# A change to a kernel

A Trainium2 kernel in Tile. Each change is traced through the code before it is run; then its result is given, and at the end why.

## The inputs

From the reference program:

~~~python
D_MODEL = 1024
BATCH = 1
SEQ = 256
DEPTH = 2
N_A_LAYERS = DEPTH // 2
N_B_LAYERS = DEPTH - N_A_LAYERS
POOL_WINDOWS = (2, 4, 8, 16)
N_POOL_GROUPS = len(POOL_WINDOWS)
POOL_GROUP = D_MODEL // N_POOL_GROUPS
HEAD_DIM = 128
N_HEADS = D_MODEL // HEAD_DIM
MOBA_BLOCK = 256
MOBA_TOPK = 3
Q_CHUNK = 64
D_FF = ((8 * D_MODEL // 3 + 255) // 256) * 256
ROPE_THETA = 10000.0
EPS = 1e-6
N_SUBLAYERS = 3
N_MOD = 3 * N_SUBLAYERS
MACARON_WEIGHT = 0.5
DEPTH_2 = 1
CHUNK = 64
Q_BLOCK = 128
SSM_WIDTH = 1024
SSM_GROUP = 16
SSM_GROUPS = SSM_WIDTH // SSM_GROUP
SSM_STATE = 64
DT_MIN = 1e-3
DT_MAX = 1e-1
MLA_HEADS = 16
QK_NOPE = 64
QK_ROPE = 32
V_HEAD = 64
Q_LORA = 256
KV_LORA = 256
MLA_WIDTH = MLA_HEADS * V_HEAD
ROPE_BASE = 10000.0
IN_SPLITS = (SSM_WIDTH, SSM_WIDTH, Q_LORA, KV_LORA, QK_ROPE, MLA_WIDTH, D_MODEL, D_MODEL)
IN_WIDTH = sum(IN_SPLITS)
_drawn_inputs = setup_inputs
def setup_inputs(seed=0):
    out = dict(first_inputs(seed))
    for name, value in second_inputs(seed + 1).items():
        if name != "x":
            out[name + "_2"] = value
    return out
def setup_inputs(seed=0):
    import zlib
    import numpy as np
    out = dict(_drawn_inputs(seed))
    spreads = {}
    factors = {'kv_norm': 5.585,
     'k_norm': 8.0,
     'q_norm': 8.0,
     'b_ada_2': 5.838,
     'g_pre_2': 8.0,
     'ssm_log_dt_2': 31.88,
     'ssm_a_re_2': 64.0,
     'ssm_a_im_2': 24.328,
     'ssm_b_re_2': 36.48,
     'ssm_b_im_2': 36.208,
     'ssm_c_re_2': 35.024,
     'ssm_c_im_2': 37.456,
     'b_glu_2': 64.0,
     'g_q_norm_2': 8.0,
     'g_kv_norm_2': 8.0,
     'g_post_2': 64.0}
    for name, (base, spread) in spreads.items():
        noise = np.random.default_rng([zlib.crc32(name.encode()), seed]).standard_normal(out[name].shape)
        drawn = base * np.exp(spread * noise) if base else spread * noise
        out[name] = __import__('jax').numpy.asarray(drawn.astype(out[name].dtype))
    for name, factor in factors.items():
        out[name] = (out[name] * factor).astype(out[name].dtype)
    return out
~~~

## The kernel

This version passes the check below. Parts that the changes do not touch are left out, as marked.

~~~python
from collections import deque
from contextlib import ExitStack
import numpy as np
import concourse.bass as bass
import concourse.tile as tile
from concourse import mybir
F32 = mybir.dt.float32
F32R = mybir.dt.float32r
BF = mybir.dt.bfloat16
I32 = mybir.dt.int32
AF = mybir.ActivationFunctionType
OP = mybir.AluOpType
PSUM = bass.MemoryType.PSUM
D = 1024
T = 256
KB = 8
FF = 2816
FB = 22
# ... lines 19 to 24 stand in the diff
def lead(l, f):
    return 3 if (l, f) == (0, 0) else 2
def _tiles_a(w, order=None):
    k, n = w.shape
    return w.reshape(k // 128, 128, n // 128, 128).transpose(2, 0, 1, 3)
def _pack(blocks):
    b = blocks.reshape(-1, 8, 128, 128)
    return np.ascontiguousarray(b.transpose(0, 2, 1, 3)).reshape(-1, 128, 1024)
def _pack_a(w):
    return _pack(_tiles_a(w).reshape(-1, 128, 128))
def _pack_b(w, width):
    k, n = w.shape
    t = w.reshape(k // 128, 128, n // width, width // 128, 128).transpose(2, 0, 3, 1, 4)
    return _pack(t.reshape(-1, 128, 128))
def _cols(v):
    return np.asarray(v).reshape(-1, 128).T
NADA = 184
ADA_PAIR = [m * 8 + k for k in range(8) for m in (0, 1)]
# ... lines 43 to 51 stand in the diff
def prepare(I):
    I = {k: np.asarray(v) for k, v in I.items()}
    A = {}
    A["xT"] = np.ascontiguousarray(I["x"][0].T.reshape(8, 128, T).transpose(1, 0, 2))
    A["c1"] = I["c"].reshape(1, D)
    A["c2"] = I["c_2"].reshape(1, D)
    rows, bias = [], []
    for l in range(2):
        wt = np.ascontiguousarray(I["ada_w"][l].T).reshape(72, 128, D)
        bt = I["ada_b"][l].reshape(72, 128)
        rows.append(wt[ADA_LAYER])
        bias.append(bt[ADA_LAYER])
        if l == 0:
            rows.append(np.ascontiguousarray(I["kv_ada_w"].T).reshape(16, 128, D))
            bias.append(I["kv_ada_b"].reshape(16, 128))
    rows.append(np.ascontiguousarray(I["w_ada_2"][0].T).reshape(24, 128, D))
    bias.append(I["b_ada_2"][0].reshape(24, 128))
    rows = np.concatenate(rows, 0).reshape(NADA, 128, D)
    A["ada"] = np.stack([np.ascontiguousarray(rows[j].reshape(128, 8, 128).transpose(2, 1, 0)).reshape(128, D)
                         if j in ON_PE else rows[j] for j in ADA_SEQ], 0)
    A["cc"] = np.ascontiguousarray(np.stack([_cols(I["c"][0]), _cols(I["c_2"][0])], 1))
    A["adab"] = np.ascontiguousarray(np.concatenate(bias, 0).T)
    A["cols"] = np.ascontiguousarray(np.concatenate(
        [_cols(I["norm_g"]), _cols(I["kv_norm"]), _cols(I["g_pre_2"]), _cols(I["g_post_2"]),
         _cols(I["pool_scale"]), _cols(I["b_glu_2"]), _cols(I["g_q_norm_2"]), _cols(I["g_kv_norm_2"])], 1))
    for l in range(2):
        for f in range(2):
            w = I["ffn_w_in"][l, f].reshape(8, 128, 2, FB, 128).transpose(3, 0, 2, 1, 4)
            n = lead(l, f)
            A[f"win{l}{f}"] = _pack(np.concatenate(
                [w[:n].transpose(1, 0, 2, 3, 4).reshape(-1, 128, 128), w[n:].reshape(-1, 128, 128)], 0))
            A[f"wout{l}{f}"] = _pack_a(I["ffn_w_out"][l, f])
    pw = I["pool_w"][0].reshape(4, 2, 128, 2, 128).transpose(0, 1, 3, 2, 4)
    A["wpool"] = _pack(np.ascontiguousarray(pw).reshape(-1, 128, 128))
    A["wkv"] = _pack_b(I["w_kv"], 512)
    A["wq"] = _pack_b(I["w_q"][0], 512)
    A["wo"] = _pack_a(I["w_o"][0])
    A["kqg"] = np.concatenate([I["k_norm"].reshape(1, 128), I["q_norm"].reshape(1, 128)], 1)
# ... lines 90 to 107 left out
    A["w2"] = np.concatenate(
# ... lines 109 to 113 left out
    A["pos"] = I["positions_2"].reshape(1, T)
# ... lines 115 to 120 left out
    A["ssv"] = np.ascontiguousarray(np.stack(
# ... lines 122 to 124 left out
    A["ssbc"] = np.ascontiguousarray(bc.reshape(128, 4, 16, 2, 16).transpose(2, 0, 1, 3, 4))
    dsk = I["ssm_d_2"][0].reshape(16, 4, 16).transpose(1, 2, 0)
    A["ssd"] = np.ascontiguousarray(np.concatenate([dsk, dsk], 1)).reshape(128, 16)
    f = np.float32
    A["k_ident"] = np.eye(128, dtype=f)
    q, k = np.arange(128)[:, None], np.arange(128)[None]
    A["k_mask"] = np.stack([np.where(k <= q, 0, -1e30), np.where(k // 64 <= q // 64, 0, -1e30)], 1).astype(f)
    A["k_fold"] = (((q - k) % 32 == 0) & (q >= 64) & (k >= 64)).astype(f)
# ... lines 133 to 136 left out
    A["k_rope"] = np.stack([np.concatenate([cs, cs], 1), np.concatenate([sn, -sn], 1)], 0).astype(f) \
# ... lines 138 to 141 left out
    A["k_freq"] = np.stack([inv2[r], sg], 1).astype(f)
    pm = np.zeros((128, 4, 384), f)
    for gi, w in enumerate((2, 4, 8, 16)):
# ... lines 145 to 150 left out
    A["k_pool"] = pm
    A["k_eye16"] = (np.arange(128)[:, None] % 16 == np.arange(16)[None]).astype(f)
    return A
def flat(ap):
    return ap.rearrange("p a b -> p (a b)")
class Stream:
    def __init__(self, nc, raw, hl, sched, depth, ahead):
        self.nc, self.raw, self.hl, self.sched = nc, raw, hl, sched
        self.depth, self.ahead = depth, ahead
        self.tiles, self.split_t = {}, {}
        self.nd = self.ns = self.nh = 0
    def dma(self, upto):
        while self.nd < min(upto, len(self.sched)):
            src, i = self.sched[self.nd]
            t = self.raw.tile([128, 8, 128], F32, name="wraw")
            self.nc.sync.dma_start(flat(t), src[i])
            self.tiles[self.nd] = t
            self.nd += 1
    def split(self, upto):
        while self.ns < min(upto, len(self.sched)):
            self.dma(self.ns + 1)
            raw = self.tiles.pop(self.ns)
            hi = self.hl.tile([128, 8, 128], F32R, name="whi")
            lo = self.hl.tile([128, 8, 128], F32R, name="wlo")
            self.nc.scalar.copy(hi, raw)
            self.nc.vector.tensor_sub(lo, raw, hi.bitcast(F32))
            self.split_t[self.ns] = (hi, lo)
            self.ns += 1
            self.dma(self.ns + self.depth)
    def next(self, hold=False):
        if not hold:
            self.split(self.nh + self.ahead)
        r = self.split_t.pop(self.nh)
        self.nh += 1
        if self.nh >= 6 and self.ahead < HLB - 1:
            self.ahead += 1
            self.depth = RAWB
        return r
class Kernel:
    def __init__(self, nc, tc, h, ctx, dbg=None):
        self.nc, self.tc, self.h, self.ctx = nc, tc, h, ctx
        self.dbg = dbg or {}
        self.bg = deque()
# ... lines 194 to 199 stand in the diff
    def pool(self, name, bufs=1, **kw):
        return self.ctx.enter_context(self.tc.tile_pool(name=name, bufs=bufs, **kw))
    def ps(self, tag):
        return self.psum.tile([128, 512], F32, name="ps" + tag, tag="ps" + tag)
    def plan(self, items, halves, skip=0):
        self.drain()
        self.bg.extend(items)
        self.rate = len(items) / max(1, halves)
        self.credit = -self.rate * skip
    def tick(self):
        self.credit += self.rate
        while self.bg and self.credit >= 1.0:
            self.credit -= 1.0
            self.bg.popleft()()
    def drain(self):
        while self.bg:
            self.bg.popleft()()
        if self.last >= 0 and self.last + 1 < NADA and ADA_SEQ[self.last + 1] in ON_PE:
            for x in range(1, 4):
# ... lines 219 to 236 stand in the diff
        mm(out, hi[:, b], ah, start=first, stop=False)
        mm(out, lo[:, b], ah, start=False, stop=False)
        mm(out, hi[:, b], al, start=False, stop=last)
    def mm3b(self, out, ah, al, whi, wlo, first, last):
        mm = self.nc.tensor.matmul
        mm(out, ah, whi, start=first, stop=False)
        mm(out, ah, wlo, start=False, stop=False)
        mm(out, al, whi, start=False, stop=last)
    def gemv_dma(self, i):
        if i < NADA and i not in self.graw:
            t = self.gpool.tile([128, D], F32, name="graw")
            self.nc.sync.dma_start(t, self.h["ada"][i])
# ... lines 249 to 255 stand in the diff
        if j >= 160 and not self.c2_in:
            self.c2_in = True
            self.nc.sync.dma_start(self.cb, self.h["c2"].to_broadcast([128, D]))
        junk = self.jpool.tile([128, D], BF, name="junk")
# ... lines 260 to 275 stand in the diff
            for i in range(n):
                nc.scalar.copy(self.grow[32 * i:32 * i + 1], ps[32 * i:32 * i + 1, :128])
            self.defer(fin3)
        def fin3():
            nc.tensor.transpose(ps[:, 256:384], self.grow, self.ident)
            nc.vector.tensor_copy(self.modc[:, js[0]:js[0] + n], ps[:, 256:256 + 32 * n:32])
            self.done.update(js)
        return mm, fin, fin3
    def gemvs(self, a, b):
        return [lambda j=j: self.gemv(j) for j in range(a, b) if j not in ON_PE]
    def need(self, a):
        for j in range(*a.indices(NADA)):
            while j not in self.done:
                self.bg.popleft()()
    def mod_ap(self, l, m):
        base = {0: 0, 1: 88, "kv": 72, "p2": 160}[l]
        if l in (0, 1) and m < 2:
            return slice(base + m, base + 16, 2)
        return slice(base + 8 * m, base + 8 * m + 8)
    def gains(self, l, ms, mc, gcol):
        V = self.nc.vector
        g = self.small.tile([128, 2, 8], F32, name="gain")
        a = self.mod_ap(l, mc)
        self.need(a)
        self.need(self.mod_ap(l, ms))
        V.scalar_tensor_tensor(g[:, 0], self.modc[:, a], 1.0, self.adab[:, a], op0=OP.add, op1=OP.add)
        V.scalar_tensor_tensor(g[:, 0], self.cols[:, gcol:gcol + 8], 32.0, g[:, 0], op0=OP.mult, op1=OP.mult)
        a = self.mod_ap(l, ms)
        V.tensor_add(g[:, 1], self.modc[:, a], self.adab[:, a])
# ... lines 305 to 311 stand in the diff
        if w is not None:
            V.tensor_scalar_mul(g, g, w)
        return g
    def st_begin(self, n):
        self.st_n, self.st_i = n, 0
        self.st_acc = [self.tmp.tile([128, T], F32, name="stacc", bufs=1)]
        self.st_last = self.tmp.tile([128, T], F32, name="stlast", bufs=1)
    def st_add(self, src, eng=None, late=None):
        nc = self.nc
        i, n = self.st_i, self.st_n
        self.st_i += 1
        if i == n - 1:
            nc.scalar.activation(self.st_last, src, AF.Square)
        elif i == 0:
            nc.scalar.activation(self.st_acc[0], src, AF.Square)
        elif late is not None and len(self.st_acc) == 1:
            self.st_acc.append(self.tmp.tile([128, T], F32, name="rbs", bufs=1))
            nc.scalar.activation(self.st_acc[1], src, AF.Square)
        else:
            sq = self.tmp.tile([128, T], F32, name="stsq", bufs=2)
            nc.scalar.activation(sq, src, AF.Square)
            acc = self.st_acc[late is not None]
            if late is not None:
                late.append(lambda: nc.vector.tensor_add(acc, acc, sq))
            else:
                (eng or nc.gpsimd).tensor_add(acc, acc, sq)
    def st_half(self, dim, gap=None):
        nc = self.nc
        self.gap = self.gemv_pe(gap) if gap else None
        if gap:
            self.gap[0](0, 3)
        self.st_ps = self.ps("C")
        n = len(self.st_acc) + 1
        for i, acc in enumerate(self.st_acc):
# ... lines 346 to 349 left out
    def st_finish(self):
        nc = self.nc
        ps = self.st_ps
        m = self.small.tile([128, 2], F32, name="stm")
# ... lines 354 to 357 left out
        nc.vector.reduce_sum(m, ps[:, 0:2 * n].rearrange("p (a b) -> p a b", a=2), axis=mybir.AxisListType.X)
        nc.vector.tensor_scalar_add(m, m, self.st_dim * EPS)
        r = self.small.tile([128, 2], F32, name="strs")
        nc.gpsimd.tensor_tensor(r, m, self.mhalf[:, 0:2], op=OP.pow)
        if self.gap:
            self.gap[0](3, 6)
            self.more()
        for th in range(2):
            nc.tensor.transpose(ps[:, 256 + th * 128:256 + (th + 1) * 128],
                                r[:, th:th + 1].to_broadcast([128, 128]), self.ident)
        if self.gap:
            self.gap[0](6, 8)
        return ps[:, 256:]
    def mod_a(self, rb, g, hi, kb):
        nc = self.nc
        hr = self.tmp.tile([128, T], F32, name="hraw", bufs=2)
        nc.vector.scalar_tensor_tensor(hr, self.X[:, kb], g[:, 0, kb:kb + 1], rb, op0=OP.mult, op1=OP.mult)
        nc.scalar.activation(hi[:, kb], hr, AF.Identity, bias=g[:, 1, kb:kb + 1])
        return hr
    def mod_b(self, hr, g, hi, lo, kb):
        self.nc.vector.scalar_tensor_tensor(lo[:, kb], hr, g[:, 1, kb:kb + 1], hi[:, kb].bitcast(F32),
                                            op0=OP.add, op1=OP.subtract)
    def modulated(self, rb, g, hi, lo):
        prev = None
        for kb in range(KB):
            hr = self.mod_a(rb, g, hi, kb)
            if kb == 2 and self.gap:
                self.gap[1]()
                self.gap = None
            if prev:
                self.mod_b(*prev)
            prev = (hr, g, hi, lo, kb)
        self.mod_b(*prev)
    def newh(self):
        hi = self.hpool.tile([128, KB, T], F32R, name="hhi")
        lo = self.hpool.tile([128, KB, T], F32R, name="hlo")
        return hi, lo
    def update(self, kb, ps, g, eng=None, late=None):
        self.nc.vector.scalar_tensor_tensor(self.X[:, kb], ps, g[:, kb:kb + 1], self.X[:, kb],
                                            op0=OP.mult, op1=OP.add)
        self.st_add(self.X[:, kb], eng, late)
    def ffn(self, hh, hl, gate_fn, n0, gap, pre, feed=None):
        nc = self.nc
        with self.tc.tile_pool(name="ffn", bufs=1) as fp:
            shi = fp.tile([128, FB, T], F32R, name="shi")
            slo = fp.tile([128, FB, T], F32R, name="slo")
            def act(i, pg, pu):
                sg = self.tmp.tile([128, T], F32, name="sg", bufs=2)
                nc.scalar.activation(sg, pg[:, :T], AF.Silu)
# ... lines 407 to 413 stand in the diff
            for k in range(KB):
                if feed:
                    feed(k)
                for i in range(n0):
                    for x in range(2):
                        if b % 8 == 0:
                            hi, lo = self.next()
                        self.mm3(pp[i][x][:, :T], hi, lo, b % 8, hh[:, k], hl[:, k], k == 0, k == 7)
                        b += 1
# ... lines 423 to 436 stand in the diff
            for n in range(KB):
                if n == KB - 2:
                    self.drain()
                p = self.ps("AB"[n % 2])
                for k in range(FB):
                    b = n * FB + k
                    if b % 8 == 0:
                        hi, lo = self.next(b >= 168)
                    self.mm3(p[:, :T], hi, lo, b % 8, shi[:, k], slo[:, k], k == 0, k == FB - 1)
                self.defer(self.update, n, p[:, :T], g)
            self.pre = pre()
            self.flush()
            self.st_half(D, gap)
    def proj_a(self, ah, al, evac, kb=KB, tiles=8, tags="AB", T_=T):
        hi = lo = None
        for n in range(tiles):
            p = self.ps(tags[n % len(tags)])
            for k in range(kb):
                b = n * kb + k
                if b % 8 == 0:
                    hi, lo = self.next()
                self.mm3(p[:, :T_], hi, lo, b % 8, ah[:, k], al[:, k], k == 0, k == kb - 1)
            evac(n, p[:, :T_])
    def pool_mixer(self, hh, hl, gate_fn, pre):
        nc = self.nc
        with self.tc.tile_pool(name="poolm", bufs=1) as pp:
            pm = pp.tile([128, 4, 384], F32, name="pm")
            nc.gpsimd.dma_start(pm, self.h["k_pool"])
            z = pp.tile([128, 2, D], F32, name="pz")
            for pr in range(2):
                hi, lo = self.next(True)
                for g2 in range(2):
                    gi = 2 * pr + g2
                    p = self.ps("AB"[g2])
                    for th in range(2):
                        for k in range(2):
                            kb = 2 * gi + k
                            w = (g2 * 2 + k) * 2
                            t = slice(th * 128, th * 128 + 128)
                            self.mm3b(p[:, th * 256:(th + 1) * 256], hh[:, kb, t], hl[:, kb, t],
                                      flat(hi[:, w:w + 2]), flat(lo[:, w:w + 2]), k == 0, k == 1)
# ... lines 478 to 480 left out
            self.st_begin(KB)
            late = []
            for n in range(KB):
# ... lines 484 to 488 left out
                prev, late = late, []
                self.update(n, p[:, :T], g, None, late if n % 2 else None)
                for f in prev:
                    f()
            self.pre = pre()
            self.st_half(D, "gpool")
    def qk_chunk(self, p, nch, th, ssq, kind):
        nc, V = self.nc, self.nc.vector
# ... lines 497 to 503 left out
        nc.gpsimd.tensor_tensor(s, s, self.mhalf[:, 0:4], op=OP.pow)
# ... lines 505 to 513 left out
        V.tensor_mul(m1, p3, tb[:, 0, th:th + 1, :].to_broadcast([128, 4, 128]))
        V.tensor_mul(m2, p3, tb[:, 1, th:th + 1, :].to_broadcast([128, 4, 128]))
# ... lines 516 to 525 left out
    def proj_b(self, ah, al, ncs, evac, kb=KB):
        hi = lo = None
        for nch in range(ncs):
            pp = [self.ps("A"), self.ps("B")]
            for k in range(kb):
                if (nch * kb + k) % 2 == 0:
                    hi, lo = self.next()
                w = ((nch * kb + k) % 2) * 4
                for th in range(2):
                    t = slice(th * 128, th * 128 + 128)
                    self.mm3b(pp[th], ah[:, k, t], al[:, k, t], flat(hi[:, w:w + 4]),
                              flat(lo[:, w:w + 4]), k == 0, k == kb - 1)
            evac(nch, pp)
    def rope_table(self, i, kind, w):
        nc, V = self.nc, self.nc.vector
# ... lines 541 to 543 left out
        nc.sync.dma_start(gb, self.h["kqg"][:, i * 128:(i + 1) * 128].to_broadcast([128, 128]))
        for a in range(2):
            V.scalar_tensor_tensor(t[:, a], t[:, a], w, gb[:, None, :].to_broadcast([128, 2, 128]),
                                   op0=OP.mult, op1=OP.mult)
        self.ropeT = {kind: t}
    def kv_project(self, hh, hl):
        nc = self.nc
        with self.tc.tile_pool(name="kvt", bufs=1) as self.ap:
# ... lines 552 to 554 left out
            def evac(nch, pp):
                while pend:
                    pend.pop(0)()
                if nch < 2:
                    for th in range(2):
                        m1 = self.qk_chunk(pp[th], nch, th, ssq, "k")
                        pend.append(lambda m1=m1, nch=nch, th=th: self.qk_transpose(m1, self.KT, nch, th))
                else:
                    for th in range(2):
                        nc.scalar.copy(self.VV[:, th, (nch - 2) * 512:(nch - 1) * 512], pp[th])
            self.proj_b(hh, hl, 4, evac)
    def attention(self, hh, hl, gate_fn, pre):
        nc, V = self.nc, self.nc.vector
        with self.tc.tile_pool(name="attn", bufs=1) as self.ap:
# ... lines 569 to 574 left out
            def evac(nch, pp):
                while pend:
                    pend.pop(0)()
                for th in range(2):
                    m1 = self.qk_chunk(pp[th], nch, th, rq, "q")
                    pend.append(lambda m1=m1, nch=nch, th=th: self.qk_transpose(m1, QT, nch, th))
            self.proj_b(hh, hl, 2, evac)
            while pend:
                pend.pop(0)()
            P, PT = {}, {}
            def s1(h):
                ps = self.ps("A")
                P[h] = self.softmax(ps, QT[:, h], self.KT[:, h], 0,
# ... lines 588 to 590 left out
            def s3(h):
                pt = PT.pop(h)
                po = self.ps("D")
                d = slice(h * 128, h * 128 + 128)
                nc.tensor.matmul(po[:, :256], self.VV[:, 0, d], pt[:, :256], start=True, stop=False)
                nc.tensor.matmul(po[:, 128:256], self.VV[:, 1, d], pt[:, 256:], start=False, stop=True)
                nc.scalar.copy(oh[:, h], po[:, :T])
                V.tensor_sub(ol[:, h], po[:, :T], oh[:, h].bitcast(F32))
            for it in range(10):
# ... lines 600 to 603 left out
                if it in (2, 5):
                    mm, fin, fin3 = self.gemv_pe("att0" if it == 2 else "att1")
                    mm(0, 8)
                if 0 <= it - 2 < 8:
                    s3(it - 2)
                if it in (3, 6):
                    fin()
                    self.pending.clear()
# ... lines 612 to 615 left out
            self.st_begin(KB)
# ... lines 617 to 620 left out
            self.st_half(D, "g11")
    def softmax(self, ps, q, k, which, scale, scales):
        nc, V = self.nc, self.nc.vector
# ... lines 624 to 628 left out
        mx = self.small.tile([128, 6], F32, name="smx", bufs=4)
        V.reduce_max(mx[:, 0:1], ps[:, 0:128], axis=mybir.AxisListType.X)
        V.reduce_max(mx[:, 1:2], ps[:, 128:384], axis=mybir.AxisListType.X)
        if scales is None:
            V.tensor_scalar_mul(mx[:, 2:4], mx[:, 0:2], -scale(0))
        else:
            V.scalar_tensor_tensor(mx[:, 2:4], mx[:, 0:2], -1.0, scales, op0=OP.mult, op1=OP.mult)
# ... lines 636 to 643 left out
    def p_transpose(self, p):
        nc = self.nc
        pt = self.ps("B")
# ... lines 647 to 651 left out
    def setup(self):
        nc, h = self.nc, self.h
        self.psum = self.pool("psum", bufs=2, space=PSUM)
        const = self.pool("const")
        self.small = self.pool("small", bufs=3)
        self.tmp = self.pool("tmp", bufs=2)
        self.xpool = self.pool("xp")
        self.hpool = self.pool("hp")
        self.wraw = self.pool("wraw", bufs=RAWB)
        self.whl = self.pool("whl", bufs=HLB)
        self.last = -1
        self.done, self.graw, self.c2_in = set(), {}, False
        def load(name, shape):
            t = const.tile(shape, F32, name=name)
            nc.sync.dma_start(t, h[name])
            return t
        self.X = self.xpool.tile([128, KB, T], F32, name="X")
        self.modc = const.tile([128, NADA], F32, name="modc")
        self.load = load
        self.const = const
    def phase1(self):
        nc, h = self.nc, self.h
        const, load = self.const, self.load
        w = []
        for l in range(2):
            w += self.wsched(f"win{l}0", 44) + self.wsched(f"wout{l}0", 22)
            w += self.wsched("wpool", 2) if l == 0 else self.wsched("wq", 8) + self.wsched("wo", 8)
            w += self.wsched(f"win{l}1", 44) + self.wsched(f"wout{l}1", 22)
            if l == 0:
                w += self.wsched("wkv", 16)
        w += self.wsched("w2", 93)
        self.ws = Stream(nc, self.wraw, self.whl, w, RAWB, HLB - 1)
        with ExitStack() as p1:
            self.gpool = p1.enter_context(self.tc.tile_pool(name="gemv", bufs=3))
# ... lines 686 to 702 stand in the diff
            nc.gpsimd.memset(self.grow, 0.0)
            self.mhalf = const.tile([128, 64], F32, name="mhalf")
            nc.vector.memset(self.mhalf, -0.5)
            self.identb = const.tile([128, 128], BF, name="identb")
            self.maskb = const.tile([128, 2, 128], BF, name="maskb")
# ... lines 708 to 743 stand in the diff
                g = self.gate(0, 5, None)
                nc.vector.tensor_mul(g, g, self.cols[:, 72:80])
                return g
            for l in range(2):
                base = 88 * l
                if l == 0:
                    hh, hl = h0
                else:
                    hh, hl = self.newh()
                    g = self.gains(l, 0, 1, 24 * l)
                    self.modulated(rb_next, g, hh, hl)
                if l == 0:
                    self.plan(self.gemvs(16, 64), 55, 6)
                else:
                    self.plan(self.merge(self.gemvs(base + 16, base + 48), ssm[2]), 60, 3)
                self.ffn(hh, hl, half_gate(l, 2), lead(l, 0), f"g{l}0",
                         lambda: self.gains(l, 3, 4, 24 * l + 8), feed if l == 0 else None)
                self.dump(f"d_x{l}0", self.X)
# ... lines 762 to 768 left out
                else:
                    self.attention(hh, hl, lambda: self.gate(1, 5, None), pre)
                self.dump(f"d_x{l}1", self.X)
# ... lines 772 to 775 left out
                self.ffn(hh, hl, half_gate(l, 8), lead(l, 1), "g01" if l == 0 else None,
                         lambda: self.gains("kv", 0, 1, 48) if l == 0 else self.gains("p2", 0, 1, 56))
                self.dump(f"d_x{l}2", self.X)
                self.drain()
                if l == 0:
# ... lines 781 to 789 left out
                    self.dump("d_KT", self.KT)
                    self.dump("d_VV", self.VV)
    @staticmethod
    def merge(a, b):
        out, ia, ib = [], 0, 0
        while ia < len(a) or ib < len(b):
            if ib >= len(b) or (ia < len(a) and ia * len(b) <= ib * len(a)):
                out.append(a[ia])
                ia += 1
            else:
                out.append(b[ib])
                ib += 1
        return out
    def vround(self, out, x, w):
        V = self.nc.vector
        V.tensor_scalar(out, x, w, MAGIC, op0=OP.mult, op1=OP.add)
        V.tensor_scalar_add(out, out, -MAGIC)
    def vexp(self, out, x, pool):
        V = self.nc.vector
        sh = list(x.shape)
# ... lines 810 to 814 left out
        V.scalar_tensor_tensor(r, k, -0.693359375, x, op0=OP.mult, op1=OP.add)
        V.scalar_tensor_tensor(r, k, 2.12194440e-4, r, op0=OP.mult, op1=OP.add)
        V.tensor_scalar(k, k, -127.0, 128.0, op0=OP.max, op1=OP.min)
        V.tensor_scalar(pi, k, 127.0, 8388608.0, op0=OP.add, op1=OP.mult)
        V.tensor_scalar_mul(p, r, 1.0 / 5040)
        for f in (720, 120, 24, 6, 2, 1):
            V.scalar_tensor_tensor(p, p, 1.0 / f, r, op0=OP.add, op1=OP.mult)
        V.scalar_tensor_tensor(out, p, 1.0, pi.bitcast(F32), op0=OP.add, op1=OP.mult)
    def vreduce(self, out, x, pool):
        V = self.nc.vector
        k = pool.tile(list(x.shape), F32, name="ek%d" % x.shape[-1], bufs=1)
        self.vround(k, x, 0.15915494309189535)
        V.scalar_tensor_tensor(out, k, -6.28125, x, op0=OP.mult, op1=OP.add)
        V.scalar_tensor_tensor(out, k, -TWO_PI_B, out, op0=OP.mult, op1=OP.add)
        V.scalar_tensor_tensor(out, k, -TWO_PI_C, out, op0=OP.mult, op1=OP.add)
        V.tensor_scalar(out, out, -3.1415925, 3.1415925, op0=OP.max, op1=OP.min)
    def vabs(self, out, x):
        self.nc.vector.scalar_tensor_tensor(out, x, -1.0, x, op0=OP.mult, op1=OP.max)
    def p2_consts(self):
        const = self.const
        self.CS = const.tile([128, T], F32, name="CS")
        self.PW = const.tile([128, 2, 8, 32], F32, name="PW")
        self.PR = const.tile([128, 2, 9, 32], F32, name="PR")
        self.A8 = const.tile([128, 3, 32], F32, name="A8")
        self.Fc = const.tile([128, 2, 32], F32, name="Fc")
        self.halfpi = const.tile([128, 1], F32, name="halfpi")
# ... lines 841 to 845 left out
    def ssm_items(self):
        nc, V, S, h = self.nc, self.nc.vector, self.nc.scalar, self.h
# ... lines 848 to 850 left out
        add = items.append
        def load0():
# ... lines 853 to 855 left out
            V.tensor_copy(flat(self.maskb), mk)
# ... lines 857 to 865 left out
            nc.sync.dma_start(st["pi"], h["pos"].to_broadcast([128, T]))
        add(load0)
# ... lines 868 to 935 left out
        for f in (par1, par2, par3, pos1, pos2, par4, par5):
            add(f)
        for i in range(1, 8, 2):
            add(lambda i=i: powers(i, min(i + 2, 8)))
        add(par6)
# ... lines 941 to 945 left out
        def bbar(b):
# ... lines 947 to 949 left out
            f = [self.Fc[:, x, 2 * b:2 * b + 2, None].to_broadcast([128, 2, 16]) for x in range(2)]
# ... lines 951 to 959 left out
        def cprod(out, x0, x1, pw, b, n, part, neg):
            p = slice(2 * b, 2 * b + 2)
            P = [pw[:, x, :, p].rearrange("p t q -> p q t")[:, :, :, None].to_broadcast([128, 2, n, 16])
                 for x in range(2)]
            X = [x[:, :, None, :].to_broadcast([128, 2, n, 16]) for x in (x0, x1)]
            m = [sp.tile([128, 2, 9, 16], F32, name="cm%d" % x, bufs=1)[:, :, :n] for x in range(2)]
            if part == 0:
                V.tensor_mul(m[0], X[0], P[0])
                V.tensor_mul(m[1], X[1], P[1])
                V.tensor_sub(out, m[0], m[1])
            else:
                V.tensor_mul(m[0], X[0], P[1])
                V.tensor_mul(m[1], X[1], P[0])
                if neg:
                    V.scalar_tensor_tensor(out, m[0], -1.0, m[1], op0=OP.mult, op1=OP.subtract)
# ... lines 975 to 999 left out
        def rmat(b):
# ... lines 1001 to 1011 left out
            V.scalar_tensor_tensor(o[:, :16], st["e16"], st["sd"][:, b:b + 1], ps[:, :16], op0=OP.mult, op1=OP.add)
            nc.sync.dma_start(self.Rd[:, b].rearrange("p j x -> j p x"), o)
        for b in range(17):
            if b < 16:
                for f in (lambda b=b: bbar(b), lambda b=b: ctab(b, 0), lambda b=b: ctab(b, 1),
                          lambda b=b: gtab(b, 0), lambda b=b: gtab(b, 1)):
                    add(f)
            if b:
                add(lambda b=b: gtrans(b - 1))
                add(lambda b=b: rmat(b - 1))
# ... lines 1022 to 1024 left out
    def hilo(self, hi, lo, src, w=None):
        S, V = self.nc.scalar, self.nc.vector
        if w is None:
            S.copy(hi, src)
            V.tensor_sub(lo, src, hi.bitcast(F32))
        else:
            S.activation(hi, src, AF.Copy, scale=w)
            V.scalar_tensor_tensor(lo, src, w, hi.bitcast(F32), op0=OP.mult, op1=OP.subtract)
    def phase2(self):
        nc, V, S, h = self.nc, self.nc.vector, self.nc.scalar, self.h
        pool = self.pool
        pp = pool("p2")
        glat = self.small.tile([128, 4], F32, name="glat")
        V.tensor_scalar_mul(glat, self.cols[:, 96:100], 16.0)
        hb = self.small.tile([128, 8], F32, name="hb")
        V.tensor_scalar_mul(hb, self.cols[:, 88:96], 0.5)
# ... lines 1041 to 1046 left out
        MM = pp.tile([128, KB, T], F32, name="MM")
        yh = pp.tile([128, KB, T], F32R, name="yh")
        yl = pp.tile([128, KB, T], F32R, name="yl")
# ... lines 1050 to 1070 left out
        for k in range(KB):
            for i in range(5):
                if b % 8 == 0:
                    hi, lo = self.next()
                self.mm3(pl[i][:, :T], hi, lo, b % 8, hh[:, k], hl[:, k], k == 0, k == KB - 1)
# ... lines 1076 to 1080 left out
        for i, src in enumerate((hh, hl)):
            t = sv.tile([128, KB, 2, 128], F32R, name="hp%d" % i, bufs=1)
# ... lines 1083 to 1088 left out
            hp.append(t)
        def latent(i):
            st = {}
            def one():
                self.st_begin(2)
                self.st_add(lat[:, 2 * i])
                self.st_add(lat[:, 2 * i + 1])
            def two():
                self.st_half(256)
            def three():
                rb = self.st_finish()
                for n in (2 * i, 2 * i + 1):
                    t = self.tmp.tile([128, T], F32, name="hraw", bufs=2)
                    V.scalar_tensor_tensor(t, lat[:, n], glat[:, n:n + 1], rb, op0=OP.mult, op1=OP.mult)
# ... lines 1103 to 1114 left out
        def v_mm(ch):
            pv = self.ps("D")
# ... lines 1117 to 1129 left out
        for q in range(4):
            pa = [self.ps("A"), self.ps("B")]
            for half in range(2):
# ... lines 1133 to 1135 left out
                for kk in range(4):
                    k = half * 4 + kk
                    for x in range(2):
                        self.mm3b(pa[x][:, :256], hp[0][:, k, x], hp[1][:, k, x], flat(hi[:, 2 * kk:2 * kk + 2]),
                                  flat(lo[:, 2 * kk:2 * kk + 2]), k == 0, k == 7)
            self.defer(u_evac, q, pa)
        self.flush()
# ... lines 1143 to 1146 left out
        with self.tc.tile_pool(name="mla", bufs=1) as self.ap:
            m = [self.ap.tile([128, 2, 32], F32, name="rm%d" % i, bufs=2) for i in range(2)]
            ar = self.A8[:, 0:1].to_broadcast([128, 2, 32])
# ... lines 1150 to 1159 left out
        zz = pb_.tile([128, KB, T], F32, name="zzs")
        tg = pb_.tile([128, KB, T], F32, name="tgs")
        ghi, glo = yh, yl
        with self.tc.tile_pool(name="ssy", bufs=2) as sy:
            TT, HH = {}, {}
            def thload(ch):
# ... lines 1166 to 1168 left out
                nc.gpsimd.memset(flat(tt), 0.0)
# ... lines 1170 to 1176 left out
            def br_evac(n, p):
                V.scalar_tensor_tensor(MM[:, n], MM[:, n], 1.0, p, op0=OP.add, op1=OP.mult)
            self.proj_a(yh, yl, br_evac, tags="CD")
            self.dump("d_MM", MM)
            def zs_evac(n, p):
                t = self.tmp.tile([128, T], F32, name="sg", bufs=2)
                S.activation(t, p, AF.Tanh, scale=0.5)
                V.scalar_tensor_tensor(zz[:, n], t, 1.0, p, op0=OP.add, op1=OP.mult)
            YF = sy.tile([128, KB, T], F32, name="YF", bufs=1)
            Y = {}
            def y_mm(ch):
# ... lines 1188 to 1190 left out
                py = self.ps("A")
# ... lines 1192 to 1208 left out
            def y_tr(ih):
                for t4 in range(2):
                    pt = self.ps("B")
# ... lines 1212 to 1222 left out
            def gelu(i):
# ... lines 1224 to 1227 left out
                V.tensor_scalar(a, a, 0.044715, 1.0, op0=OP.mult, op1=OP.add)
                V.tensor_mul(a, a, y)
                S.activation(b, a, AF.Tanh, scale=0.7978845608028654)
                V.scalar_tensor_tensor(a, b, 1.0, y, op0=OP.add, op1=OP.mult)
# ... lines 1232 to 1240 left out
        for n in range(KB):
            pa, pb = self.ps("A"), self.ps("B")
            for p in (pa, pb):
                hi, lo = self.next()
                for k in range(KB):
                    self.mm3(p[:, :T], hi, lo, k, ghi[:, k], glo[:, k], k == 0, k == 7)
            t = self.tmp.tile([128, T], F32, name="sg", bufs=2)
            r = self.tmp.tile([128, T], F32, name="sf", bufs=2)
            S.activation(t, pb[:, :T], AF.Tanh, bias=hb[:, n:n + 1], scale=0.5)
            V.scalar_tensor_tensor(t, t, 1.0, zz[:, n], op0=OP.add, op1=OP.mult)
            V.scalar_tensor_tensor(r, pa[:, :T], self.cols[:, 80 + n:81 + n], t, op0=OP.add, op1=OP.mult)
            self.hilo(rh[:, n], rl[:, n], r, 0.25)
        pc_ = self.pool("p2c")
        mh = pc_.tile([128, KB, T], F32R, name="mh")
        ml = pc_.tile([128, KB, T], F32R, name="ml")
        def brs_evac(n, p):
            t = self.tmp.tile([128, T], F32, name="sg", bufs=2)
            V.scalar_tensor_tensor(t, tg[:, n], 1.0, p, op0=OP.add, op1=OP.mult)
# ... lines 1259 to 1262 left out
        gpost = self.gate("p2", 2, None)
        V.scalar_tensor_tensor(gpost, gpost, -1.0, self.cols[:, 64:72], op0=OP.add, op1=OP.mult)
        V.tensor_scalar_mul(gpost, gpost, 32.0)
        O = zz
        self.st_begin(KB)
        def out_evac(n, p):
            S.activation(O[:, n], p, AF.Copy, scale=gpost[:, n:n + 1])
            self.st_add(p)
        self.proj_a(mh, ml, out_evac, tags="AB")
        self.st_half(D)
        rb = self.st_finish()
        for n in range(KB):
            V.tensor_mul(O[:, n], O[:, n], rb)
            (nc.gpsimd if n % 2 else V).tensor_add(O[:, n], O[:, n], self.X[:, n])
            if n % 2:
                nc.sync.dma_start(h["out"][:, n - 1:n + 1], O[:, n - 1:n + 1])
    def mla(self, hh, hl, lhi, llo, krs, MM, yh, yl):
        nc, V, S = self.nc, self.nc.vector, self.nc.scalar
        ap = self.ap
        KT = ap.tile([128, 16, T], F32, name="mKT")
        VM = ap.tile([128, 2, D], F32, name="mV")
        tgm = MM
        nc.sync.dma_start(KT[64:128], krs[64:128, None, :].to_broadcast([64, 16, T]))
        def kn_evac(n, p):
            S.copy(KT[0:64, 2 * n], p[0:64])
            S.copy(KT[0:64, 2 * n + 1], p[64:128])
        self.proj_a(lhi[:, 2:], llo[:, 2:], kn_evac, kb=2, tags="CD")
# ... lines 1290 to 1292 left out
        self.proj_b(lhi[:, 2:], llo[:, 2:], 2, v_evac, kb=2)
        scale = 96.0 ** -0.5
        Q, Z, P, PT, PO = {}, {}, {}, {}, {}
        def s1(hd):
            P[hd] = self.softmax(self.ps("A"), Q[hd], KT[:, hd], 1, lambda th: scale, None)
        def s2(hd):
            PT[hd] = self.p_transpose(P.pop(hd))
        def s3(hd):
            pt = PT.pop(hd)
            i, x = divmod(hd, 2)
            if x == 0:
                PO[i] = self.ps("D")
# ... lines 1305 to 1308 left out
            if x:
                y = self.tmp.tile([128, T], F32, name="sf", bufs=2)
                V.scalar_tensor_tensor(y, PO.pop(i)[:, :T], 0.5, Z.pop(i), op0=OP.mult, op1=OP.mult)
# ... lines 1312 to 1322 left out
        def tile8():
            hi, lo = self.next()
            p = self.ps("C")
            for k in range(KB):
                self.mm3(p[:, :T], hi, lo, k, hh[:, k], hl[:, k], k == 0, k == 7)
            return p[:, :T]
        def zm(n):
# ... lines 1330 to 1333 left out
            V.scalar_tensor_tensor(Z[n], t, 1.0, p, op0=OP.add, op1=OP.mult)
# ... lines 1335 to 1337 left out
        for grp in range(4):
            hi, lo = self.next()
            q = ap.tile([128, 4, T], F32, name="mQ", bufs=2)
            for pr in range(2):
# ... lines 1342 to 1348 left out
                V.tensor_mul(q[64:128, 2 * pr:2 * pr + 2], p3[64:128],
                             self.CS[64:128, None, :].to_broadcast([64, 2, T]))
# ... lines 1351 to 1375 left out
def kernel(**inputs):
# ... lines 1377 to 1383 left out
    h["out"] = nc.dram_tensor("out", (128, KB, T), F32, kind="ExternalOutput").ap()
# ... lines 1385 to 1388 left out
    return np.ascontiguousarray(o.transpose(1, 0, 2).reshape(D, T).T).reshape(1, T, D)
~~~

## The check

Each version is built for the chip and then run in the instruction-level simulator with its race detector on. The run must end, and the outputs must be finite and agree with the reference within bounds. A version can fail by a data race, a semaphore race, a deadlock, NaN or inf, wrong values, a read of memory that it has not written, or a refusal by the build. The simulator fills memory that was never written with NaN and refuses most reads of bytes that still belong to an earlier tile. Tile gives a tile its slot at its first write; tiles of one tag take their slots in the order in which the code first writes them, while other ready work may be reordered; a deadlock over slots is found when the kernel is built. The race detector takes semaphore waits and drains, with what follows from them, as order. Queue order serves between TensorE's matmuls and transposes, except in the row-tile case below; on another engine it does not order a compute instruction's write after an earlier compute instruction's read, whatever the distance. It also counts as data races, when nothing orders them, two engines on one PSUM bank and 32-partition quadrant, reads included; two matmuls from different row tiles of one tiling mode into one bank and quadrant; and two Pool instructions in which different Q7 cores both read or both write the same 16 partitions, the cores being counted from each operand's start partition. A wait on an engine's compute instruction covers its earlier compute instructions. Most reads of SBUF or PSUM bytes last written under another tensor's name are refused, padding included.

## Change 1, to the kernel above

~~~diff
--- before.py
+++ after.py
@@ -19,6 +19,7 @@
 EPS = 1e-6
 PI = 3.141592653589793
 RAWB, HLB = 5, 5
+LAG = 1
 MAGIC = 12582912.0
 TWO_PI_B = 0.00193500518798828125
 TWO_PI_C = float(2 * PI - 6.28125 - TWO_PI_B)
@@ -43,9 +44,10 @@
 ADA_LAYER = ADA_PAIR + list(range(16, 72))
 GAPS = {"g00": (64, 65, 66), "gpool": (88, 89, 90), "g01": (104, 105, 106), "g10": (128, 129, 130),
         "att0": (136, 137, 138), "att1": (139, 140, 141), "g11": (152, 153, 154)}
-ON_PE = {j for r in GAPS.values() for j in r}
-ADA_SEQ = []
-for a0, a1, gap in ((0, 64, "g00"), (64, 64, "gpool"), (64, 104, "g01"), (104, 136, "g10"), (0, 0, "att0"),
+HEAD_PE = ()
+ON_PE = {j for r in GAPS.values() for j in r} | {2 * k + x for k in HEAD_PE for x in (0, 1)}
+ADA_SEQ = list(range(16))
+for a0, a1, gap in ((16, 64, "g00"), (64, 64, "gpool"), (64, 104, "g01"), (104, 136, "g10"), (0, 0, "att0"),
                     (0, 0, "att1"), (136, 152, "g11"), (152, 184, None)):
     ADA_SEQ += [j for j in range(a0, a1) if j not in ON_PE] + list(GAPS.get(gap, ()))
 ADA_POS = {j: i for i, j in enumerate(ADA_SEQ)}
@@ -194,6 +196,8 @@
         self.pending = deque()
         self.rate = 0.0
         self.credit = 0.0
+        self.calls = 0
+        self.late = None
     def dump(self, name, t):
         if name in self.dbg:
             self.nc.sync.dma_start(self.h[name], t)
@@ -219,18 +223,26 @@
                 self.gemv_dma(self.last + x)
     def next(self, hold=False):
         w = self.ws.next(hold)
-        self.flush()
+        self.calls += 1
+        self.flush(self.calls)
         if not hold:
             self.tick()
         return w
     def more(self):
         if self.ws.ns < self.ws.nh + HLB - 1:
             self.ws.split(self.ws.ns + 1)
-    def defer(self, f, *a):
-        self.pending.append((f, a))
-    def flush(self):
-        now, self.pending = self.pending, deque()
-        for f, a in now:
+    def defer(self, f, *a, lag=1):
+        self.pending.append((self.calls + lag, f, a))
+    def after(self, f=None):
+        prev, self.late = self.late, f
+        if prev:
+            prev()
+        if f:
+            self.defer(lambda: self.after() if self.late is f else None)
+    def flush(self, upto=None):
+        upto = self.calls + 99 if upto is None else upto
+        while self.pending and self.pending[0][0] <= upto:
+            _, f, a = self.pending.popleft()
             f(*a)
     def mm3(self, out, hi, lo, b, ah, al, first, last):
         mm = self.nc.tensor.matmul
@@ -249,7 +261,7 @@
             self.graw[i] = t
     def gemv_tile(self, j):
         i = self.last = ADA_POS[j]
-        for x in range(3):
+        for x in range(1 if i < 14 else 3):
             self.gemv_dma(i + x)
         return self.graw.pop(i)
     def gemv(self, j):
@@ -260,16 +272,16 @@
         self.nc.vector.scalar_tensor_tensor(junk, self.gemv_tile(j), 1.0, self.cb, op0=OP.mult, op1=OP.mult,
                                             accum_out=self.modc[:, j:j + 1])
         self.done.add(j)
-    def gemv_pe(self, key):
+    def gemv_pe(self, key, ts=None):
         nc = self.nc
-        js = GAPS[key]
-        ts = [self.gemv_tile(j) for j in js]
+        js = GAPS[key] if ts is None else key
+        ts = ts or [self.gemv_tile(j) for j in js]
         n = len(js)
         ps = self.ps("C")
         x = int(js[0] >= 160)
-        def mm(lo, hi):
+        def mm(lo, hi, rows=range(n)):
             for k in range(lo, hi):
-                for i in range(n):
+                for i in rows:
                     nc.tensor.matmul(ps[32 * i:32 * i + 1, :128], self.cc[:, x, k:k + 1],
                                      ts[i][:, k * 128:(k + 1) * 128], start=k == 0, stop=k == KB - 1)
         def fin():
@@ -305,7 +317,7 @@
         return g
     def gate(self, l, m, w):
         V = self.nc.vector
-        g = self.small.tile([128, 8], F32, name="gate")
+        g = self.small.tile([128, 8], F32, name="gate8")
         a = self.mod_ap(l, m)
         self.need(a)
         V.scalar_tensor_tensor(g, self.modc[:, a], 1.0, self.adab[:, a], op0=OP.add, op1=OP.add)
@@ -407,7 +419,7 @@
                 s = self.tmp.tile([128, T], F32, name="sf", bufs=2)
                 nc.vector.tensor_mul(s, sg, pu[:, :T])
                 nc.scalar.copy(shi[:, i], s)
-                nc.vector.tensor_sub(slo[:, i], s, shi[:, i].bitcast(F32))
+                self.after(lambda: nc.vector.tensor_sub(slo[:, i], s, shi[:, i].bitcast(F32)))
             tags = ("AB", "DD", "AB")
             pp = [[self.ps(t) for t in tags[i]] for i in range(n0)]
             b = 0
@@ -423,14 +435,14 @@
             for i in range(n0):
                 self.defer(act, i, *pp[i])
             for i in range(n0, FB):
-                pg, pu = self.ps("A"), self.ps("B")
+                pg, pu = [self.ps(t) for t in tags[i % 3]]
                 for half in range(2):
                     hi, lo = self.next()
                     for kk in range(4):
                         k = half * 4 + kk
                         self.mm3(pg[:, :T], hi, lo, 2 * kk, hh[:, k], hl[:, k], k == 0, k == 7)
                         self.mm3(pu[:, :T], hi, lo, 2 * kk + 1, hh[:, k], hl[:, k], k == 0, k == 7)
-                self.defer(act, i, pg, pu)
+                self.defer(act, i, pg, pu, lag=min(LAG, 2 * (FB - 1 - i) + 1))
             g = gate_fn()
             self.st_begin(KB)
             hi = lo = None
@@ -686,17 +698,21 @@
             self.jpool = p1.enter_context(self.tc.tile_pool(name="junk", bufs=1))
             self.kvp = p1.enter_context(self.tc.tile_pool(name="kvp", bufs=1))
             self.cb = self.jpool.tile([128, D], F32, name="cb")
+            self.KT = self.kvp.tile([128, 8, T], F32, name="KT")
+            self.VV = self.kvp.tile([128, 2, D], F32, name="VV")
+            crow = self.VV[0:1, 0]
+            nc.sync.dma_start(crow, h["c1"])
             for i in range(2):
                 nc.sync.dma_start(self.X[:, 4 * i:4 * i + 4], h["xT"][:, 4 * i:4 * i + 4])
-            nc.sync.dma_start(self.cb, h["c1"].to_broadcast([128, D]))
             self.gemv_dma(0)
+            self.cc = load("cc", [128, 2, 8])
             self.gemv_dma(1)
             self.ident = load("k_ident", [128, 128])
             self.cols = load("cols", [128, 100])
             self.adab = load("adab", [128, NADA])
-            self.cc = load("cc", [128, 2, 8])
-            self.gemv_dma(2)
-            self.ws.dma(RAWB)
+            self.ws.dma(1)
+            onesr = const.tile([1, 128], F32, name="onesr")
+            nc.vector.memset(onesr, 1.0)
             self.ones = const.tile([128, 1], F32, name="ones")
             nc.vector.memset(self.ones, 1.0)
             self.grow = const.tile([128, 128], F32, name="grow")
@@ -708,36 +724,76 @@
             self.p2_consts()
             self.sp = p1.enter_context(self.tc.tile_pool(name="ssmb", bufs=2))
             ssm = self.ssm_items()
-            self.KT = self.kvp.tile([128, 8, T], F32, name="KT")
-            self.VV = self.kvp.tile([128, 2, D], F32, name="VV")
+            spare = {}
+            for i, k in enumerate(HEAD_PE):
+                t = (flat(self.KT), self.VV.rearrange("p a b -> p (a b)"))[i % 2]
+                spare[k] = [t[:, :D], t[:, D:]]
+            def head_dma(k, n):
+                for x in range(2):
+                    if k in spare:
+                        nc.sync.dma_start(spare[k][x], h["ada"][2 * k + x])
+                    else:
+                        self.gemv_dma(2 * k + x)
+                self.ws.dma(n)
+            def head_gemv(k, x):
+                self.last = 2 * k + 1
+                if k not in spare:
+                    self.gemv(2 * k + x)
+                    return
+                if x == 0:
+                    pe[k] = self.gemv_pe((2 * k, 2 * k + 1), spare[k])
+                pe[k][0](0, KB, (x,))
+                if x == 1:
+                    pe[k][1]()
+                    self.flush()
+            pe = {}
             self.st_begin(KB)
-            for kb in range(KB):
-                self.st_add(self.X[:, kb], nc.vector)
+            for i in range(2):
+                p = self.ps("D")
+                nc.tensor.matmul(p, onesr, crow[:, i * 512:(i + 1) * 512], start=True, stop=True)
+                nc.scalar.activation(self.cb[:, i * 512:(i + 1) * 512], p, AF.Silu)
+                for kb in range(4):
+                    self.st_add(self.X[:, 4 * i + kb], nc.vector)
+            nc.scalar.activation(self.cc[:, 0], self.cc[:, 0], AF.Silu)
+            head_dma(1, 2)
             self.st_half(D)
-            nc.scalar.activation(self.cb, self.cb, AF.Silu)
-            nc.scalar.activation(self.cc[:, 0], self.cc[:, 0], AF.Silu)
-            self.gemv(0)
+            head_gemv(0, 0)
+            head_gemv(0, 1)
+            head_dma(2, 3)
             rb = self.st_finish()
-            self.gemv(1)
+            weights = [0, 0, 3, 3, 4, 5, 6, 7]
+            splits = [1, 2, 3, 3, 4, 5, 6, 6]
             rbs = self.tmp.tile([128, T], F32, name="rbs", bufs=1)
             nc.scalar.copy(rbs, rb)
             g0 = self.small.tile([128, 2, 8], F32, name="gain")
             h0 = self.newh()
+            weights = [0, 0, 3, 3, 4, 5, 6, 7]
+            weights = [0, 0, 3, 3, 4, 5, 6, 7]
+            splits = [1, 2, 3, 3, 4, 5, 6, 6]
+            V = nc.vector
+            hg = self.small.tile([128, 2, 8], F32, name="gate")
+            V.tensor_scalar_add(hg[:, 1], self.adab[:, 1:16:2], 1.0)
+            V.tensor_scalar_mul(hg[:, 0], self.cols[:, 0:8], 32.0)
+            V.tensor_mul(hg[:, 1], hg[:, 1], hg[:, 0])
             def feed(k):
-                V = nc.vector
-                self.ws.ahead = self.ws.depth = 2
+                self.ws.ahead = self.ws.depth = 0
                 c = slice(k, k + 1)
                 a = slice(2 * k + 1, 2 * k + 2)
-                V.scalar_tensor_tensor(g0[:, 0, c], self.modc[:, a], 1.0, self.adab[:, a], op0=OP.add, op1=OP.add)
-                V.scalar_tensor_tensor(g0[:, 0, c], self.cols[:, c], 32.0, g0[:, 0, c], op0=OP.mult, op1=OP.mult)
+                V.scalar_tensor_tensor(g0[:, 0, c], self.modc[:, a], hg[:, 0, c], hg[:, 1, c],
+                                       op0=OP.mult, op1=OP.add)
                 a = slice(2 * k, 2 * k + 1)
                 V.tensor_add(g0[:, 1, c], self.modc[:, a], self.adab[:, a])
                 hr = self.mod_a(rbs, g0, h0[0], k)
-                if k < 7:
-                    self.gemv(2 * k + 2)
+                if k + 1 < KB:
+                    head_gemv(k + 1, 0)
                 self.mod_b(hr, g0, h0[0], h0[1], k)
-                if k < 7:
-                    self.gemv(2 * k + 3)
+                self.ws.split(splits[k])
+                if k + 1 < KB:
+                    head_gemv(k + 1, 1)
+                else:
+                    self.ws.ahead = self.ws.depth = 2
+                if k + 3 < KB:
+                    head_dma(k + 3, weights[k + 3])
             def half_gate(l, m):
                 return lambda: self.gate(l, m, 0.5)
             def pool_gate():
~~~

### Trace

**Step 1. Hunks in order.**
- Constants: `LAG = 1`, `HEAD_PE = ()`. `ADA_SEQ` starts as `list(range(16))`, and its first loop row starts at 16.
- `Kernel.__init__`, `next`, `defer`, `after`, `flush`: deferred work gets a due number from `self.calls`; `self.late` holds one postponed function.
- `gemv_tile`: prefetches 1 tile instead of 3 for i < 14 (tag `graw`, 3 slots). `gemv_pe`: optional `ts` and `rows`.
- `gate`: tag `gate8` instead of `gate`.
- `ffn`: the `slo` subtraction goes through `after`; PSUM tags rotate `AB`, `DD`, `AB`; `act` is deferred with a lag.
- Setup in `phase1`: KT and VV are made early, `crow` is row 0 of VV, `onesr` is new, cb comes from a matmul into tag D, the `cc` load moves, and `ws.dma(RAWB)` becomes `ws.dma(1)`.
- Head: `head_dma`, `head_gemv`, `weights`, `splits`, `hg`, and a new `feed`.

**Step 2. Column order.** `HEAD_PE` is empty, so `ON_PE` is the old set. Its smallest member is 64, so 0..15 followed by 16..63 equals the former 0..63. `ADA_SEQ` and the packed `ada` are unchanged, and position equals j below 64.

**Step 3. Flush order.** Does the queue ever hold a late due number in front of an early one? `min(LAG, 2 * (FB - 1 - i) + 1)` is 1 for all i, including i=21, and every other lag is 1. Due numbers therefore never decrease. An item deferred at calls=c runs at the next `next()`, as before. An item added during `flush(c)` is due at c+1 and stays queued. A bare `flush()` has upto = calls+99 and also takes the newly added ones; the `after` lambda adds nothing when called without f, so the loop ends.

**Step 4. The postponed `slo`.** With n0=3 the first flush runs act 0, 1, 2. Act 0 stores f0. Act 1 writes its `sf` tile, then `after` runs f0, reading s0. Act 2 then writes a third `sf` tile, whose slot's previous reader f0 is already emitted: two slots suffice. The lambda captures `i` and `s` of its own `act` call, so no late binding occurs. Middle trip: act(10) runs at i=11's first `next`, and its subtraction at the second. Last trip: act(21) runs at `next` for b=0 of the output projection and first emits sub 20. The check `self.late is f` holds at b=8, so sub 21 is emitted there. `slo[:, 21]` is first read at k=21, b=21, after both. The closing `flush()` leaves nothing for the pool's exit.

**Step 5. PSUM rotation.** At i=3 tags A and B get a third tile when lead is 3. Its first write follows `self.next()`, which emits acts 0 to 2, so both earlier tiles have their readers. At i=4 the D pair follows act(1). At i=7 the D pair needs act(4), emitted at i=5. With n0=2, i=2 takes AB: act(0) is emitted by the `next` before its first matmul.

Could a background item that takes tag D while pg and pu hold both slots form a cycle? The tags of the ssm items' PSUM tiles are left out. Should one use D, its first write waits for `act` of that pair. By data, that act needs only matmuls and weights, none of which need the item's result; whether the item's write stands ahead of those matmuls in TensorE's order is not weighed here. By data, the printed lines give no cycle.

**Step 6. `graw` slots.** Positions 0 and 1 are loaded, then `head_dma(1, 2)` loads 2 and 3. That is a fourth tile on three slots, emitted before `gemv(0)`. Is this a deadlock? Tile 3's first write waits for the reader of tile 0. `gemv(0)` needs cb, tile 0 and junk, which come from crow, the D matmuls and their Silu, none behind tile 3. It can be scheduled first. Then gemv 0 and 1, and 4 and 5 are loaded: 5 waits for gemv(2), which needs tile 2, already placed. In feed(0), gemv 2 and 3 precede the load of 6 and 7. In feed(4), `head_dma(7, 7)` loads 14 and 15. In feed(6), gemv(14) finds 14 and 15 present and adds 16; gemv(15) adds 17. No popped index is loaded again. Junk has one slot, with writes on VectorE only, in order.

**Step 7. Weight stream.** With ahead=depth=0 in the head, `next` splits nothing itself, so `split_t.pop` depends on `splits`. There are six blocks per k:
- k=0: b=0 needs entry 0; splits[0]=1.
- k=1: b=8 needs 1; splits[1]=2.
- k=2: b=16 needs 2; splits[2]=3.
- k=3: b 18..23, none.
- k=4: b=24 needs 3; 4.
- k=5: b=32 needs 4; 5.
- k=6: b=40 needs 5; 6.
- k=7: none.

At k=6 nh reaches 6 and sets ahead=1, depth=5; feed(7) resets to 0, then to 2. The i=3 `next` splits up to 8: entry 6 is loaded (`weights[7]` is 7), and `dma(9)` brings 7 and 8. Raw entry 5 reuses slot 0, read in feed(0); `whi` entry 5 reuses entry 0's slot, whose last matmul was in k=1. No KeyError and no slot cycle.

**Step 8. cb through TensorE.** `crow = self.VV[0:1, 0]` is [1, 1024] and is loaded from `c1`, (1, 1024). `onesr` [1, 128] is memset on VectorE first. Each matmul has K=1, M=128, N=512: one 2 KiB bank, start=True. Multiplying by 1.0 and adding nothing gives c in every partition. ScalarE reads PSUM and writes both 512-column halves of cb, so cb is fully written before `gemv(0)`. Two D tiles fit two slots. Another row tile in the same bank would have to be a later D tile, and that is written only after ScalarE's read releases the slot. VV is later overwritten by `kv_project`, which Tile orders after the two matmul reads. KT and VV keep their names.

**Step 9. Statistics and moved loads.** `st_add` is called 4 + 4 times in kb order, so st_i runs 0..7 and the last goes to `st_last`. `cc` is loaded before its Silu, and `ones` is written before `st_half`. The gap is None there, so `more` is not called.

**Step 10. Gains.** `hg[:, 1]` = (adab + 1)·32·cols and `hg[:, 0]` = 32·cols, over columns 1, 3, ..15 of adab: 8 values. The new line gives modc·32·cols + (adab+1)·32·cols, the old formula. `hg[:, 0, c]` is a legal [128, 1] scalar, and all operands start at partition 0. `hg` alone uses tag `gate`, so the [128, 8] gates under `gate8` never take its slot. feed(k) reads modc columns 2k and 2k+1, written by feed(k-1), or by the two calls before for k=0.

**Step 11. Background and space.** The plan has 48 items at rate 48/55, skip 6; the six head calls leave the credit at 0 or below, and the first item runs at the eighth call, after position 15. Growth is about 0.5 KiB for `onesr` plus small gate slots; the total cannot be formed.

**Step 12. Weighing.** No fault was found. The riskiest new access is the read of `slo[:, 21]`, closed by the deferred `self.after() if self.late is f` emitted at b=8. After it comes the fourth `graw` load before `gemv(0)`, closed by gemv(0)'s independence of that load. The residue of doubt is the unseen tags of background PSUM tiles and the unseen space total. The forecast is a pass.

Verdict before the run: it passes the check (chance of passing: 89 in 100).

### Result

The version passed the check.

## Why change 1 passed

A near version deadlocked:

~~~text
DeadlockException: Deadlock detected!
Tile sf_518 (needed by I-519, InstTensorTensor from kernel.py::413) is waiting for a slot of tag 'sf' (without tag= or offset=, a tile's tag is its name) of pool 'tmp' (bufs=2); all of that tag's slots are held by sf_508, sf_513.
Tile wraw_555 (needed by I-556, InstDMACopy from kernel.py::168) is waiting for a slot of tag 'wraw' (without tag= or offset=, a tile's tag is its name) of pool 'wraw' (bufs=5); all of that tag's slots are held by wraw_498, wraw_504, wraw_549, wraw_551, wraw_553.
If the tiles on a line above must be live at the same time, raise bufs= for their tag or give some of them another tag.
[cut]
~~~

From that version to this one:

~~~diff
--- before.py
+++ after.py
@@ -198,4 +198,5 @@
         self.credit = 0.0
         self.calls = 0
+        self.late = None
     def dump(self, name, t):
         if name in self.dbg:
@@ -233,4 +234,10 @@
     def defer(self, f, *a, lag=1):
         self.pending.append((self.calls + lag, f, a))
+    def after(self, f=None):
+        prev, self.late = self.late, f
+        if prev:
+            prev()
+        if f:
+            self.defer(lambda: self.after() if self.late is f else None)
     def flush(self, upto=None):
         upto = self.calls + 99 if upto is None else upto
@@ -413,5 +420,5 @@
                 nc.vector.tensor_mul(s, sg, pu[:, :T])
                 nc.scalar.copy(shi[:, i], s)
-                self.defer(nc.vector.tensor_sub, slo[:, i], s, shi[:, i].bitcast(F32))
+                self.after(lambda: nc.vector.tensor_sub(slo[:, i], s, shi[:, i].bitcast(F32)))
             tags = ("AB", "DD", "AB")
             pp = [[self.ps(t) for t in tags[i]] for i in range(n0)]
~~~

The tight place is tag `sf` in `ffn`, with `bufs=2`. For `lead(0, 0)` = 3, one `flush` runs `act` three times in a row, and each `act` writes a new `sf` tile that the `slo` subtraction must still read. In this version the second `act` calls `self.after(...)`, and `if prev: prev()` emits the first subtraction before the third `act` writes its tile. Two slots are therefore enough.

In the near version the subtraction was queued with `self.defer(nc.vector.tensor_sub, ...)`, due at `self.calls + 1`. The running `flush` stops at `self.pending[0][0] <= upto`, so all three acts came before any subtraction. The message fits this: `sf_518`, needed by I-519 (InstTensorTensor), waits while `sf_508` and `sf_513` hold both slots. I-519 is likely the third `tensor_mul(s, sg, pu[:, :T])`. The `wraw_555` line shows the weight stream stuck as well, likely a consequence. The message does not print the whole cycle, so why the later subtractions could not be scheduled first stays open.

The rule for this place, from the code and the message: with `bufs=2`, emit the reader that frees the oldest `sf` tile before the tag's third tile is written. It is no general must: the fourth `graw` load is emitted before `gemv(0)`, the reader of the first, on three slots, and this version passed. Later on, `self.defer(lambda: self.after() if self.late is f else None)` emits each remaining subtraction at the next `next()`.

On a chip. No chip run of this version is shown, and a pass in the simulator leaves that open.

The trace in hindsight. The forecast was right. Step 4 decided it: act 1 runs f0 before act 2 writes the third `sf` tile, which is exactly what the near version lacked. One statement in step 4 is false: "act(21) runs at `next` for b=0 of the output projection and first emits sub 20". act(20) runs at i=21's first `next()`, so its lambda emits sub 20 at i=21's second, before act(21); the pass does not depend on this. Step 12 ranked `slo[:, 21]` above the tighter `sf` slots. Step 5 rested on unprinted PSUM tags of the background items, and step 11 on a space total that cannot be formed; the passing build settles both for this version.

To carry over. When the last reader of a rotating tile is postponed, count how many producers one flush can run in a row, and check that the reader of the oldest tile is emitted before the write that needs its slot.
